# A change to a kernel

A Trainium2 kernel in Tile. Each change is traced through the code before it is run; then its result is given, and at the end why.

## The inputs

From the reference program:

~~~python
D_MODEL = 1024
BATCH = 1
SEQ = 256
DEPTH = 2
CHUNK = 64
HEAD_DIM = 128
MIX_WIDTH = D_MODEL
RET_WIDTH = MIX_WIDTH // 2
SB_WIDTH = MIX_WIDTH - RET_WIDTH
N_RET_HEADS = RET_WIDTH // HEAD_DIM
N_SB_HEADS = SB_WIDTH // HEAD_DIM
D_FF = ((8 * D_MODEL // 3 + 255) // 256) * 256
SB_BLOCK = 128
ROPE_BASE = 10000.0
EPS = 1e-6
IN_WIDTHS = (RET_WIDTH, RET_WIDTH, RET_WIDTH, RET_WIDTH, SB_WIDTH, SB_WIDTH, SB_WIDTH)
IN_WIDTH = sum(IN_WIDTHS)
IN_SPLITS = tuple(int(c) for c in np.cumsum(IN_WIDTHS)[:-1])
GRID_W = 64
CTX_LEN = 256
N_MOD = 9
D_FF_2 = int(math.ceil(8 * D_MODEL / 3 / 128)) * 128
FFN_RES = 0.5
NEG_INF = -1e30
A_WIDTH = D_MODEL // 4
A_HEADS = 4
A_HEAD_DIM = A_WIDTH // A_HEADS
CHUNK_2 = 128
B_WIDTH = D_MODEL // 2
B_HEADS = 4
B_V_DIM = B_WIDTH // B_HEADS
B_QK_DIM = B_V_DIM // 2
C_WIDTH = D_MODEL // 4
C_HEAD_DIM = 64
C_HEADS = C_WIDTH // C_HEAD_DIM
C_KV_HEADS = 2
C_GROUP = C_HEADS // C_KV_HEADS
WINDOW = 128
BLK = 128
W_UV_A = 2 * A_WIDTH
def setup_inputs(seed=0):
    out = dict(first_inputs(seed))
    for name, value in second_inputs(seed + 1).items():
        if name != "x":
            out[name + "_2"] = value
    return out
def setup_inputs(seed=0):
    import zlib
    import numpy as np
    out = dict(_drawn_inputs(seed))
    spreads = {}
    factors = {'ret_norm_g': 5.776,
     'sb_norm_g': 3.325,
     'norm2_g': 3.087,
     'final_g': 2.813,
     'norm_pre_2': 4.546,
     'norm_post_2': 5.186,
     'gmlp_v_gain_2': 25.357,
     'gmlp_b_s_2': 73.425,
     'diff_subln_2': 200.0,
     'swa_sink_2': 8.0}
    for name, (base, spread) in spreads.items():
        noise = np.random.default_rng([zlib.crc32(name.encode()), seed]).standard_normal(out[name].shape)
        drawn = base * np.exp(spread * noise) if base else spread * noise
        out[name] = __import__('jax').numpy.asarray(drawn.astype(out[name].dtype))
    for name, factor in factors.items():
        out[name] = (out[name] * factor).astype(out[name].dtype)
    return out
~~~

## The kernel

This version passes the check below. Parts that the changes do not touch are left out, as marked.

~~~python
import math
import inspect
from contextlib import ExitStack
import numpy as np
import concourse.bass as bass
import concourse.tile as tile
from concourse import mybir
from concourse._compat import with_exitstack
F32 = mybir.dt.float32
F32R = mybir.dt.float32r
I32 = mybir.dt.int32
AF = mybir.ActivationFunctionType
# ... lines 13 to 15 left out
P = 128
D = 1024
S = 256
KT = D // P
DEPTH = 2
DFF = 2816
NJ = DFF // P
EPS = 1e-6
# ... lines 24 to 26 left out
GW = 1024
R_SLOTS = 5
RAW_SLOTS = 4
# ... lines 30 to 35 stand in the diff
MP0 = 2
CLS_H = 0.5
CLS_T = 0.5
# ... lines 39 to 47 left out
PR_H = 0
# ... lines 49 to 51 left out
L_TR = -3500.0
# ... lines 53 to 125 left out
CLASS = {"part": 3, "head": CLS_H, "tr": CLS_T, "post": CLS_P, "row_last": CLS_R, "row_add": CLS_A, "rfac": CLS_F,
# ... lines 127 to 129 left out
class Meter:
    def __init__(self):
        self.free = {"v": 0.0, "a": 0.0, "pe": 0.0}
        self.at, self.last = 0.0, None
        self.act_set = None
        self.spawned = []
    def op(self, e, ns):
        at = self.at if e == self.last else self.at + LATENCY[self.last]
        self.at = self.free[e] = max(at, self.free[e]) + ns
        self.last = e
# ... lines 140 to 145 stand in the diff
        n = 1
        for d in args[1 if op == "tensor_reduce" else 0].shape[1:]:
            n *= d
        aps = sum(1 for a in list(args[2:]) + [kw.get(x) for x in ("bias", "scale", "accum_out")]
                  if a is not None and hasattr(a, "shape"))
# ... lines 151 to 156 left out
        if self.name == "a":
            if op == "activation" and args[2].name in ACT_SET and ACT_SET[args[2].name] != self.meter.act_set:
                self.meter.act_set = ACT_SET[args[2].name]
                self.meter.op("a", 1283.0)
# ... lines 161 to 166 left out
    def __getattr__(self, op):
        f = getattr(self.eng, op)
        if op == "dma_start":
            return f
        def go(*args, **kw):
# ... lines 172 to 177 stand in the diff
        self.pe = PE_NS.get(kind, 0)
        self.banks = BANKS.get(kind, 1) if self.pe else 0
        self.start = self.done = None
        self.cls = CLASS.get(kind, 1)
        self.first = False
        self.keep = 0
        self.frees = 0
        self.live = 0
        self.end = 0.0
class Tail:
    def __init__(self, gen, unit, at, last, n):
        self.gen, self.unit, self.at, self.last, self.n = gen, unit, at, last, n
        self.after(next(gen))
# ... lines 191 to 196 stand in the diff
        super().__init__()
        self.name, self.prio = name, prio
    def add(self, kind, fn, grans=(), deps=()):
        u = Unit(kind, fn, tuple(grans), tuple(deps), self)
        for g in u.grans:
            g.left += 1
        self.append(u)
        return u
def run(streams, grans, r_slots, raw_slots, load, split, meter):
    for i, g in enumerate(grans):
# ... lines 207 to 210 left out
    free = meter.free
# ... lines 212 to 223 left out
        at = 0.0
# ... lines 225 to 229 left out
    def runway():
        w = 0.0
        seen = set()
        for s in streams:
            for u in s[pos[s]:pos[s] + 24]:
# ... lines 235 to 238 left out
                if any(d.start is None and d not in seen for d, _ in u.deps):
# ... lines 240 to 243 left out
    def finish(u):
        nonlocal banks
        u.done = u.end
        banks += u.banks - u.keep + u.frees
        if u.first:
            for _ in range(raw_slots):
                issue(0.0)
    def add_tail(gen, u, at, last):
        nonlocal n_tail
        n_tail += 1
        tails.append(Tail(gen, u, at, last, n_tail))
        if u is not None:
            u.live += 1
    def take_spawned(u):
        todo, meter.spawned = meter.spawned, []
# ... lines 259 to 265 stand in the diff
        take_spawned(u)
        if nxt is not None:
            x.after(nxt)
            return
        tails.remove(x)
        if u is None:
            if x.n_piece % 2 == 1:
                ready_at.append(x.at + LATENCY[x.last])
# ... lines 274 to 278 left out
        if u.live == 0:
            finish(u)
    while True:
        best = None
        jobs = []
        for s in streams:
# ... lines 285 to 305 left out
            if best is None or (at, s.prio) < best[:2]:
                best = (at, s.prio, u)
        i, p = divmod(piece, 2)
        cls_w = 2
        at_w = None
        if i < len(grans) and i < len(raw_at) and (i < r_slots or grans[i - r_slots].free is not None):
            at_w = raw_at[i] if i < r_slots else max(raw_at[i], grans[i - r_slots].free)
        if at_w is not None or any(x.unit is None for x in tails):
            n = len(ready_at)
            left = 4 - (piece - 2 * n)
            if t + runway() - (max(free["v"], free["a"]) + left * SPLIT) < SLACK:
                cls_w = CLS_W
        if at_w is not None:
# ... lines 319 to 329 stand in the diff
            return
        if best is not None and (job is None or best[0] <= job[0]):
            at, _, u = best
# ... lines 333 to 337 left out
            meter.at, meter.last, free["pe"] = at, None, at
            f = u.fn()
            t = free["pe"] + 35.0
            if at < cold:
                t += min(t - at, (cold - at) / 2)
            meter.at = max(meter.at, t)
            for g in u.grans:
                g.start = at
                g.left -= 1
                if g.left == 0:
                    g.free = t
# ... lines 349 to 355 left out
        b, cls, at, u, x = job
# ... lines 357 to 377 left out
def tile_two_blocks(ctx: ExitStack, tc, io, out):
    nc = tc.nc
    meter = Meter()
    V, A = Engine(nc.vector, "v", meter), Engine(nc.scalar, "a", meter)
# ... lines 382 to 385 left out
    hl_p = ctx.enter_context(tc.tile_pool(name="hl_p", bufs=R_SLOTS))
    wk = ctx.enter_context(tc.tile_pool(name="wk", bufs=1))
    sm = ctx.enter_context(tc.tile_pool(name="sm", bufs=4))
    ps_mm = ctx.enter_context(tc.tile_pool(name="ps_mm", bufs=8, space=PSUM))
# ... lines 390 to 392 left out
    dr = ctx.enter_context(tc.tile_pool(name="dr", bufs=1, space=bass.MemoryType.DRAM))
    res = [wk.tile([P, 2, D], F32, name=f"res{c}") for c in range(2)]
    X, H = 0, 1
    vecs = cpool.tile([P, 306], F32, name="vecs")
    V_N1, V_N2, V_RET, V_SB, V_SUB = 0, 16, 32, 40, 48
    V_C, V_PRE, V_POST, V_BM = 50, 66, 114, 162
    sc = cpool.tile([P, 2, KT], F32, name="sc")
    modt = [cpool.tile([P, 2, 72], F32, name=f"modt{l}") for l in range(DEPTH)]
    gain = [[cpool.tile([P, 3, KT], F32, name=f"gain{l}{c}") for c in range(2)] for l in range(DEPTH)]
    coefd = [dr.tile([48, P], F32, name=f"coefd{l}") for l in range(DEPTH)]
    lamt = cpool.tile([P, DEPTH], F32, name="lamt")
    sinkt = cpool.tile([P, DEPTH, 4], F32, name="sinkt")
    subg = cpool.tile([P, DEPTH], F32, name="subg")
    ytile = [None, None]
    otile = [None, None]
    fo = [None, None]
    ssq = [None, None]
    u_half = {}
    ctab = [None, None]
    def t2k(shape, name):
        return wk.tile(shape, F32, tag="t2k", name=name, bufs=4)
    def t1k(shape, name):
        return wk.tile(shape, F32, tag="t1k", name=name, bufs=3)
# ... lines 416 to 425 left out
    def mm3(ps, lh, ll, rh, rl, first, last):
        PE.matmul(ps, lh, rh, start=first, stop=False)
        PE.matmul(ps, lh, rl, start=False, stop=False)
        PE.matmul(ps, ll, rh, start=False, stop=last)
    def proj(ps, gs, y):
        for k in range(KT):
            for m, g in enumerate(gs):
                mm3(ps[:, m, :], wsl(g, 0, k, 0, P), wsl(g, 1, k, 0, P), y[:, 0, k, :], y[:, 1, k, :],
                    k == 0 and m == 0, k == KT - 1 and m == 1)
    def proj_t(ps, gp, y):
        for b in range(2):
            for k in range(KT):
                g = gp[k // 4]
                mm3(ps[:, b, :], y[:, 0, k, b * P:(b + 1) * P], y[:, 1, k, b * P:(b + 1) * P],
# ... lines 440 to 453 stand in the diff
                V.scalar_tensor_tensor(y, a, 1.5, y, op0=ALU.add, op1=ALU.mult)
        return y
# ... lines 456 to 462 stand in the diff
                      start=True, stop=True)
    def sq_piece(c, b, e, src):
        if b == 0 and e == 0:
            ssq[c] = sm.tile([P, 2, 2], F32, tag=f"ssq{c}", name="ssq", bufs=2)
# ... lines 467 to 476 stand in the diff
    def tail_of(*stages):
        def gen():
            for eng, fn in stages:
# ... lines 480 to 500 stand in the diff
                    ytile[c] = wk.tile([P, 2, KT, S], F32R, tag=f"y{c}", name=f"y{c}")
                y, z = ytile[c], box["z"]
                ps = mm_ps([P, 2, S], "mm_y")
                for j in range(2):
                    k = 2 * i + j
                    for b in range(2):
                        PE.transpose(ps[:, j, b * P:(b + 1) * P], z[:, b, k * P:(k + 1) * P], ident)
                def tail():
                    ks = [(2 * i + j, ps[:, j, :]) for j in range(2)]
                    yield A
                    for k, q in ks:
                        if shift_of is None:
                            A.activation(y[:, 0, k, :], q, AF.Copy, scale=gain_of(k))
                        else:
                            A.activation(y[:, 0, k, :], q, AF.Identity, bias=shift_of(k), scale=gain_of(k))
                    yield V
                    if shift_of is None:
                        for k, q in ks:
                            V.scalar_tensor_tensor(y[:, 1, k, :], q, gain_of(k), y[:, 0, k, :],
                                                   op0=ALU.mult, op1=ALU.subtract)
                        return
                    t = [t1k([P, S], "t") for _ in range(2)]
                    for (k, q), t_ in zip(ks, t):
                        V.scalar_tensor_tensor(t_, q, gain_of(k), y[:, 0, k, :], op0=ALU.mult, op1=ALU.subtract)
                    for (k, q), t_ in zip(ks, t):
# ... lines 526 to 532 stand in the diff
        return u
    def pre_raw(gain_of, deps_lo, deps_hi, keep):
        box = {}
        def tr(i):
            def fn():
                if i == 0:
                    ytile[X] = wk.tile([P, 2, KT, S], F32R, tag="y0", name="y0")
                y = ytile[X]
                ps = mm_ps([P, 2, S], "mm_y")
                for j in range(2):
                    for b in range(2):
                        PE.transpose(ps[:, j, b * P:(b + 1) * P], res[X][:, b, (2 * i + j) * P:(2 * i + j + 1) * P],
                                     ident)
                def tail():
                    ks = [(2 * i + j, ps[:, j, :]) for j in range(2)]
                    yield A
                    for k, q in ks:
                        A.activation(y[:, 0, k, :], q, AF.Copy, scale=gain_of(k))
                    yield V
                    for k, q in ks:
                        V.scalar_tensor_tensor(y[:, 1, k, :], q, gain_of(k), y[:, 0, k, :],
                                               op0=ALU.mult, op1=ALU.subtract)
                return tail
            return fn
# ... lines 557 to 563 stand in the diff
            bcast(ps, box["r"])
            def tail():
                yield A
                w = wk.tile([P, 3, S], F32, tag=keep, name="rfac")
                box["rb"], box["cos"], box["sin"] = w[:, 0], w[:, 1], w[:, 2]
                A.copy(w[:, 0], ps[:, :S])
                yield V
                if keep == "B0":
                    V.tensor_mul(w[:, 1:3], T1["rope1"].rearrange("p (c n) -> p c n", c=2),
                                 w[:, 0:1].to_broadcast([P, 2, S]))
# ... lines 574 to 604 stand in the diff
                    if mode == "sb":
                        t = wk.tile([P, 2, D], F32, tag=f"A{c}", name=f"fo{c}")
                        fo[c] = [[t[:, x, y * 512:(y + 1) * 512] for y in range(2)] for x in range(2)]
                    else:
                        fo[c] = [[None, None], [None, None]]
                if mode == "sb":
                    ps = mm_ps([P, 512], "mm_r")
                else:
                    if first:
                        fo[c][b][e] = mm_ps([P, 512], "mm_f")
                    ps = fo[c][b][e]
                op, cl = (True, True) if mode == "sb" else (first, last)
                for k in range(2):
                    xh, xl = (t[:, b * P:(b + 1) * P] for t in src_of(k))
                    mm3(ps, xh, xl, wsl(gp[e], 0, k, 0, 512), wsl(gp[e], 1, k, 0, 512),
                        op and k == 0, cl and k == 1)
                def tail():
                    if mode == "sb":
                        if first:
                            yield A
                            A.copy(fo[c][b][e], ps)
                        else:
                            yield V
                            V.tensor_add(fo[c][b][e], fo[c][b][e], ps)
# ... lines 629 to 641 stand in the diff
            u.banks = int(first or mode == "sb")
            u.keep = int(first and mode != "sb")
            u.frees = int(last and mode == "res")
# ... lines 645 to 651 stand in the diff
            def fn():
                y = ytile[c]
                ps = mm_ps([P, 2, S], "mm_c")
                proj(ps, (gg[j], gu[j]), y)
                def tail():
                    if fac is None:
                        yield A
                        sg = t1k([P, S], "sg")
                        A.activation(sg, ps[:, 0, :], AF.Silu)
                        yield V
                        V.tensor_mul(sg, sg, ps[:, 1, :])
                    else:
                        yield V, fac["u"]
                        gu_ = t2k([P, 2, S], "gu")
                        sg = gu_[:, 0]
                        V.tensor_mul(gu_, ps, fac["rb"].unsqueeze(1).to_broadcast([P, 2, S]))
                        yield A
                        A.activation(sg, sg, AF.Silu)
                        yield V
                        V.tensor_mul(sg, sg, gu_[:, 1])
                    yield A
                    if j == 0:
                        abox["t"] = wk.tile([P, 4, 2, S], F32R, tag=f"B{c}", name=f"a{c}")
                    hl = abox["t"][:, j % 4]
                    A.copy(hl[:, 0, :], sg)
                    yield V
                    V.tensor_sub(hl[:, 1, :], sg, hl[:, 0, :])
                    abox[j] = hl
                return tail
            cols[j] = st.add("col", fn, grans=[gg[j], gu[j]], deps=dep if j == 0 else ())
            pace.append(cols[j])
        def row(s):
            def src(k):
# ... lines 685 to 691 stand in the diff
                row(j // 2 - 1)
        return row(NJ // 2 - 1)
    def load_m(ap, n):
# ... lines 695 to 698 left out
    def load_rows(ap, n):
        return [[Gran(ap[i * GC:(i + 1) * GC, 512 * e:512 * (e + 1)].rearrange("(k p) n -> p k n", p=P), "row")
                 for e in range(2)] for i in range(n)]
# ... lines 702 to 704 left out
    sx = Stream("x", 2)
    sh = Stream("h", PR_H)
# ... lines 707 to 711 left out
    pace0, pace1 = [], []
# ... lines 713 to 748 left out
        ps = at_ps([P, 512], "at_v")
# ... lines 750 to 752 left out
        ps = at_ps([P, 512], "at_v")
        n = [(16, 50), (66, 96), (162, 72), (234, 72)]
        for r, (at, m) in zip(tok["rows"], n):
# ... lines 756 to 762 left out
        V.tensor_reduce(sl, pr, axis=AX.X, op=ALU.add)
# ... lines 764 to 771 left out
    u.first = True
    u_s1 = sx.add("start1", start1)
    u_s2 = sat.add("start2", start2, deps=[(u_s1, 25000.0)])
    mod_done = {}
    totals = {}
    def mod_units(l, lo, hi, pace, after, buffers):
# ... lines 778 to 786 left out
            def fn():
                if g == g0 and c == 0:
                    M["raw"], M["acc"] = buffers()
                    for n in range(len(M["raw"])):
                        load(g + n)
                r = M["raw"][g % len(M["raw"])]
                if k == 0:
                    V.tensor_scalar_mul(M["acc"][i % 2][c], r, sc[:, c, k:k + 1])
                else:
                    V.scalar_tensor_tensor(M["acc"][i % 2][c], r, sc[:, c, k:k + 1], M["acc"][i % 2][c],
                                           op0=ALU.mult, op1=ALU.add)
                if c == 1:
                    load(g + len(M["raw"]))
            return fn
        def total(i, c, e):
            def fn():
                ps = mm_ps([P, 4, P], "mm_t")
                m = modt[l][:, c, 8 * i + 4 * e:8 * i + 4 * e + 4]
                for j in range(4):
                    PE.transpose(ps[:, j, :], M["acc"][i % 2][c][:, (4 * e + j) * P:(4 * e + j + 1) * P], ident)
                def tail():
                    yield V
                    V.tensor_reduce(m, ps, axis=AX.X, op=ALU.add)
                    at = V_BM + 72 * l + 8 * i + 4 * e
                    V.tensor_add(m, m, vecs[:, at:at + 4])
                return tail
            return fn
        def fin(j):
            cf = sm.tile([P, 2, KT], F32, tag="cf", name="cf", bufs=1)
            pre = vecs[:, V_PRE + (l * 3 + j) * 8:V_PRE + (l * 3 + j) * 8 + 8]
            post = vecs[:, V_POST + (l * 3 + j) * 8:V_POST + (l * 3 + j) * 8 + 8]
# ... lines 818 to 836 left out
        for g in range(g0, g1):
            i, k = divmod(g, 8)
            dep = ([(u_part, MGAP)] if g > g0 else [(pace, 0.0)]) + after
# ... lines 840 to 850 left out
    def mgain(l, c, j):
        return lambda k: gain[l][c][:, j, k:k + 1]
    def mshift(l, c, j):
        return lambda k: modt[l][:, c, 24 * j + k:24 * j + k + 1]
# ... lines 855 to 860 left out
    def block1_layer(l, dep):
        gw = load_mix(io["w_in"][l], IN1 // GC, (4, 5, 12, 13))
        B = {}
# ... lines 864 to 873 left out
        u, fac = pre_raw(lambda k: vecs[:, V_N1 + 8 * l + k:V_N1 + 8 * l + k + 1], *dep, "B0")
        first = [(u, L_TR)]
        ev = {}
        def rope(name, gi):
            def fn():
                ps = mm_ps([P, 2, S], "mm_c")
                proj(ps, gw[gi], ytile[X])
                def tail():
                    yield V, fac["u"]
                    hb = gi % 2
                    dst = B[name][:, 2 * hb:2 * hb + 2, :]
                    t2 = t2k([P, 2, S], "rt")
                    cos = fac["cos"].unsqueeze(1).to_broadcast([P, 2, S])
                    V.tensor_mul(dst, ps, cos)
                    for a, b in ((0, 64), (64, 0)):
                        sn = fac["sin"][b:b + 64].unsqueeze(1).to_broadcast([64, 2, S])
                        V.tensor_mul(t2[a:a + 64], ps[b:b + 64], sn)
                    V.tensor_add(dst, dst, t2)
                return tail
            return fn
        def plain(name, gi, scale):
            def fn():
                if gi == 10:
                    alloc1()
                ps = mm_ps([P, 2, S], "mm_c")
                proj(ps, gw[gi], ytile[X])
                def tail():
                    yield V, fac["u"]
                    hb = gi % 2
                    dst = B[name][:, 2 * hb:2 * hb + 2, :]
                    rb = fac["rb"].unsqueeze(1).to_broadcast([P, 2, S])
                    if scale != 1.0:
                        V.scalar_tensor_tensor(dst, ps, scale, rb, op0=ALU.mult, op1=ALU.mult)
                    else:
                        V.tensor_mul(dst, ps, rb)
                    if name == "rg":
                        yield A
                        A.activation(dst, dst, AF.Silu)
                return tail
            return fn
        def tokm(name, gi):
            def fn():
                ps = mm_ps([P, 2, GC], "mm_c")
                proj_t(ps, gw[gi], ytile[X])
                def tail():
                    yield A, fac["u"]
                    hb = gi % 2
                    for b in range(2):
                        A.mul(B[name][:, b, hb * GC:(hb + 1) * GC], ps[:, b, :], fac["r"][:, b:b + 1])
                return tail
            return fn
        order = [(plain("sk", 10, 1.0), 10, "sk0"), (plain("sq", 8, 128 ** -0.5), 8, "sq0"),
# ... lines 926 to 930 left out
        for fn, gi, nm in order:
            ev[nm] = sx.add("rope1" if nm[:2] in ("rk", "rq") else "proj", fn, grans=gw[gi], deps=first)
            first = ()
# ... lines 934 to 940 left out
        for h in range(4):
# ... lines 942 to 959 left out
            def r3(h=h):
                ps = at_ps([P, 512], "at_m")
                PE.matmul(ps[:, :S], T1["sb1"][:, C_ONED:C_ONED + P], B["ro"][:, h, :], start=True, stop=True)
                def tail():
# ... lines 964 to 966 left out
                    A.activation(B["rq2"][:, h, :], B["ro"][:, h, :], AF.Square)
                return tail
            ret.append((r1, r2, r3))
        def head_stats(src, name):
            def f():
                ps = st_ps("st_h")
                for h in range(4):
                    for b in range(2):
                        PE.matmul(ps[:, 2 * h + b:2 * h + b + 1], B[src][:, h, b * P:(b + 1) * P], onec[:, 0:1],
# ... lines 976 to 982 stand in the diff
        for h in range(4):
            def s1(h=h):
                ps = at_ps([P, 512], "at_z")
                scores(ps, B["sk"], B["sq"], h)
                def tail():
                    yield A
                    if h % 2 == 0:
                        B["zz"] = wk.tile([P, 2, 384], F32, tag="p", name="z", bufs=3)
                    z = B["zz"][:, h % 2, :]
                    e = t2k([P, 384], "e")
                    A.copy(z, ps[:, :384])
                    A.activation(e, ps[:, :384], AF.Abs)
                    A.activation(e, e, AF.Exp, scale=-1.0)
                    A.activation(e, e, AF.Ln, bias=1.0)
                    yield V
                    sp = t2k([P, 384], "sp")
# ... lines 999 to 1072 left out
        def sdep(part, h):
            i = h // 2
            return [[(ev[f"sk{i}"], 0.0), (ev[f"sq{i}"], 0.0)], [], [(ev[f"sv{i}"], 0.0)]][part]
# ... lines 1076 to 1079 left out
        us = sat.add("hstat", head_stats("sq2", "srs"), deps=[(u, 0.0)])
        usa = sat.add("happly", sapply, deps=[(us, 0.0)])
# ... lines 1082 to 1084 left out
        go = load_rows(io["w_out"][l], 4)
        for n_, i in enumerate((2, 3, 0, 1)):
            dep = [(ura, 0.0)] if i == 0 else ([(usa, 0.0)] if i == 2 else ())
# ... lines 1088 to 1094 stand in the diff
                ctab[X] = wk.tile([P, D], F32, tag="coef0", name="fing")
# ... lines 1096 to 1116 stand in the diff
        return [t[:, x, :] for t in r for x in range(2)], [[a[:, x, 0, :], a[:, x, 1, :]] for x in range(2)]
    def mod_buf2():
        r = wk.tile([P, 2, D], F32, tag="k2", name="modraw")
        r2 = [wk.tile([P, D], F32, tag="p", name="modraw", bufs=3) for _ in range(2)]
        a = wk.tile([P, 2, D], F32, tag="v2", name="modacc")
        a2 = [wk.tile([P, D], F32, tag="wt", name="modacc", bufs=2) for _ in range(2)]
        return [r[:, 0, :], r[:, 1, :]] + r2, [[a[:, 0, :], a[:, 1, :]], a2]
    mod_units(0, 0, 2, pace0[1], [(u_s2, 0.0)], mod_buf1)
    urk.deps += ((totals[0, 1], 0.0),)
    mod_units(0, 2, 4, pace0[23], [(u_s2, 0.0)], mod_buf1)
# ... lines 1127 to 1129 left out
    def open2():
        for b in range(2):
            for e in range(2):
                sq_piece(H, b, e, rpiece(H, b, e))
        C2["t"] = wk.tile([P, N_C2], F32, tag="c2", name="tab_c2")
        G.dma_start(C2["t"], io["tab_c2"])
    u_open = sh.add("start1", open2, deps=[(usa1, 0.0), (mod_done[0, 0], 0.0), (totals[0, 3], 0.0)])
    u_open.pe = u_open.banks = 0
    ORDER = [5, 6, 7, 8, 9, 2, 3, 4, 1, 0]
    def attn2(l, c, main, gw, kv_only, dep, kvdeps):
        B = {}
# ... lines 1141 to 1166 left out
        def step(name, fn, g, deps=(), after=None):
# ... lines 1168 to 1184 left out
        def roped(name, gi, dst_of, scale, nop, deps=()):
            box = {}
            def fn():
                if name == "kb0":
                    alloc()
                ps = colps(gi)
                def tail():
                    yield A
                    t = dst_of() if c == H else t2k([P, 2, S], "kr")
                    if scale == 1.0:
                        A.copy(t, ps)
                    else:
                        A.mul(t, ps, scale)
                    box["t"] = t
                return tail
# ... lines 1200 to 1203 left out
            def fn():
                ps = mm_ps([P, 2, GC], "mm_c")
                proj_t(ps, gw[7 + i], ytile[c])
                def tail():
                    yield A
                    A.copy(K2["v"][:, n0:n0 + 2, i * GC:(i + 1) * GC], ps)
                return tail
            step(f"vb{i}", fn, gw[7 + i])
        def kcvc():
            box = {}
            def fn():
                ps = colps(9)
                def tail():
                    yield A
                    t = t2k([P, 2, S], "kcr")
                    A.copy(t, ps)
                    box["t"] = t
                return tail
            def after():
# ... lines 1223 to 1227 left out
                def tail():
                    yield A
                    A.copy(K2["vc"][:, n0:n0 + 2, :].rearrange("p b n -> p (b n)"), ps[:, :S])
                    if c == X:
                        yield from rot()
# ... lines 1233 to 1237 left out
        def uvv():
            def fn():
                ps = mm_ps([P, 2, GC], "mm_c")
                proj_t(ps, gw[1], ytile[c])
                def tail():
                    yield A
                    vf = B["gv"]
                    A.activation(vf, ps, AF.Gelu_apprx_tanh)
                    yield V
                    v = vf.rearrange("p b n -> p (b n)").rearrange("p (a d) -> p a d", d=64)
                    q = t2k([P, 8, 64], "t2")
# ... lines 1249 to 1255 stand in the diff
                    V.tensor_mul(vf, vf, K2["vg"].unsqueeze(1).to_broadcast([P, 2, GC]))
                return tail
            step("v", fn, gw[1])
        def uvu():
            def fn():
                ps = colps(0)
                return tail_of((A, lambda: A.activation(B["gu"], ps, AF.Gelu_apprx_tanh)))
            step("u", fn, gw[0])
        roped("kb0", 5, lambda: K2["k"][:, 0:2, half], 1.0, 1, [dep] + ([(totals[l, 8], 0.0)] if c == H else kvdeps[:1]))
# ... lines 1265 to 1271 left out
        if c == H or l == DEPTH - 1:
            def layer_consts():
                ws = t2k([P, 4, P], "wsr")
                nc.sync.dma_start(ws, io["gmlp_w_s_2"][l].rearrange("h p q -> p h q"))
# ... lines 1276 to 1297 left out
        def ptile():
            return wk.tile([P, 2, 512], F32, tag="p", name="p", bufs=3)
        def small():
            return sm.tile([P, 8], F32, tag="sx", name="sx", bufs=5)
# ... lines 1302 to 1323 left out
        for h in range(4):
            for b in range(2):
# ... lines 1326 to 1349 left out
                def avf(h=h):
# ... lines 1351 to 1354 left out
                    def tail():
# ... lines 1356 to 1358 left out
                        A.activation(B["bq"], ps[:, :S], AF.Square)
                    return tail
                def bst(h=h):
                    if h == 0:
                        B["brv"] = sm.tile([P, 8], F32, tag=f"brv{c}", name="brv", bufs=1)
                    ps = st_ps("st_h")
                    for e in range(2):
                        PE.matmul(ps[:, e:e + 1], B["bq"][:, e * P:(e + 1) * P], onec[:, 0:1], start=True, stop=True)
                    def tail():
# ... lines 1368 to 1374 stand in the diff
                              (avf, [(ev["vb0"], 0.0), (ev["vb1"], 0.0)], bst) if b == 1 else None))
        for v in range(2):
            for g in range(2):
                for b in range(2):
                    hh = v * 2 + g
                    def sc(v=v, g=g, b=b, hh=hh):
# ... lines 1381 to 1383 left out
                        def tail():
# ... lines 1385 to 1390 left out
                            yield from soft([(p, ps, x)], sinkt[:, l, hh:hh + 1])
# ... lines 1392 to 1424 left out
                    V.tensor_add(t[:, i], ps[:, i], K2["bs"][:, i, :].unsqueeze(1).to_broadcast([P, 2, P]))
                tf = t.rearrange("p i b n -> p i (b n)")
                V.tensor_mul(tf, tf, B["gu"])
# ... lines 1428 to 1450 left out
        post = []
        last = ub = None
        for i in range(len(items)):
# ... lines 1454 to 1457 left out
            todo, post = post, []
# ... lines 1459 to 1476 left out
        while post:
            todo, post = post, []
# ... lines 1479 to 1481 left out
    def own_end(f, nc_, nr):
        gg, gu, gd = f
        own = []
        def new(g):
            own.append(Gran(g.ap, g.kind))
            return own[-1]
        r = [list(gg), list(gu), [list(q) for q in gd]]
        for j in range(NJ):
            if j >= NJ - nc_:
                r[0][j], r[1][j] = new(gg[j]), new(gu[j])
            for s in ([j // 2 - 1] if j >= 3 and j % 2 == 1 else []) + ([NJ // 2 - 1] if j == NJ - 1 else []):
                if s >= NJ // 2 - nr:
                    r[2][s] = [new(g) for g in gd[s]]
        gd[-1][1].then = own
        return r
    def own_start(fh, fx, n):
        own = []
        for j in range(n):
            for i in range(2):
                fx[i][j] = Gran(fh[i][j].ap, "m")
# ... lines 1502 to 1508 stand in the diff
        f0 = (load_m(io["ffn_w_gate_2"][l, 0], NJ), load_m(io["ffn_w_up_2"][l, 0], NJ),
              load_rows(io["ffn_w_down_2"][l, 0], 11))
        gw = load_mix(io["w_in_2"][l], 10, (1, 7, 8))
        qcw = io["w_in_2"][l][:, 4 * GC:5 * GC].rearrange("(k p) (v g d) -> p k v g d", p=P, v=2, g=2)
        gw[4] = [Gran([qcw[:, :, v, g, :] for v in range(2)], "m") for g in range(2)]
        go = [load_rows(io["w_out_2"][l], 4) for _ in range(2)]
        f1 = (load_m(io["ffn_w_gate_2"][l, 1], NJ), load_m(io["ffn_w_up_2"][l, 1], NJ),
              load_rows(io["ffn_w_down_2"][l, 1], 11))
        ff = {H: (f0, f1), X: (own_end(f0, OWN_C, OWN_R), f1 if last else own_end(f1, OWN_C, OWN_R))}
        go_x = [g for i in (1, 2, 0, 3) for g in go[X][i]]
        if last:
            pass
        else:
            (f1[1][OWN_A - 1] if OWN_A else go[H][3][1]).then += go_x
            own_start(f1, ff[X][1], OWN_A + OWN_B)
# ... lines 1524 to 1536 stand in the diff
            od, ev = attn2(l, c, main, gw, last and c == H, (u, L_TR), kvdeps)
            if c == H:
# ... lines 1539 to 1541 left out
            for n_, i in enumerate((1, 2, 0, 3)):
                def src(k, i=i, c=c):
                    o = otile[c]
# ... lines 1545 to 1565 stand in the diff
                    if g.idx is None:
                        g.idx = len(seen)
                        seen.append(g)
    def load(i):
# ... lines 1570 to 1572 left out
        if isinstance(g.ap, list):
            for e, ap in enumerate(g.ap):
# ... lines 1575 to 1595 left out
def kernel(**inputs):
# ... lines 1597 to 1602 left out
    arrays, io = {}, {}
    tabs = const_tables()
    for name in _INS + list(tabs):
        a = tabs[name] if name in tabs else _np.ascontiguousarray(inputs[name])
        arrays[f"in_{name}_dram"] = a
        io[name] = nc.dram_tensor(f"in_{name}_dram", a.shape, _mybir.dt.from_np(a.dtype), kind="ExternalInput").ap()
# ... lines 1609 to 1613 left out
~~~

## The check

Each version is built for the chip and then run in the instruction-level simulator with its race detector on. The run must end, and the outputs must be finite and agree with the reference within bounds. A version can fail by a data race, a semaphore race, a deadlock, NaN or inf, wrong values, a read of memory that it has not written, or a refusal by the build. The simulator fills memory that was never written with NaN and refuses most reads of bytes that still belong to an earlier tile. Tile gives a tile its slot at its first write; tiles of one tag take their slots in the order in which the code first writes them, while other ready work may be reordered; a deadlock over slots is found when the kernel is built. The race detector takes semaphore waits and drains, with what follows from them, as order. Queue order serves between TensorE's matmuls and transposes, except in the row-tile case below; on another engine it does not order a compute instruction's write after an earlier compute instruction's read, whatever the distance. It also counts as data races, when nothing orders them, two engines on one PSUM bank and 32-partition quadrant, reads included; two matmuls from different row tiles of one tiling mode into one bank and quadrant; and two Pool instructions in which different Q7 cores both read or both write the same 16 partitions, the cores being counted from each operand's start partition. A wait on an engine's compute instruction covers its earlier compute instructions. Most reads of SBUF or PSUM bytes last written under another tensor's name are refused, padding included.

## Change 1, to the kernel above

~~~diff
--- before.py
+++ after.py
@@ -30,6 +30,8 @@
 SLACK = 2500.0
 SPLIT = 620.0
 CLS_W = 0
+CHAIN = 130.0
+BONUS = 150.0
 DIST = 2
 XMODE = "ps"
 MGAP = 0.0
@@ -140,6 +142,7 @@
     def spawn(self, gen):
         self.spawned.append((gen, self.at, self.last))
 class Engine:
+    chained = False
     def __init__(self, eng, name, meter):
         self.eng, self.name, self.meter = eng, name, meter
     def ns(self, op, args, kw):
@@ -172,6 +175,8 @@
             self.meter.op(self.name, self.ns(op, args, kw))
             return f(*args, **kw)
         return go
+class Chained:
+    name, chained = "v", True
 class Unit:
     def __init__(self, kind, fn, grans, deps, stream):
         self.kind, self.fn, self.grans, self.deps, self.stream = kind, fn, grans, deps, stream
@@ -191,6 +196,7 @@
     def after(self, y):
         e, self.dep = y if isinstance(y, tuple) else (y, None)
         self.eng = e.name
+        self.chained = e.chained
 class Stream(list):
     __hash__ = object.__hash__
     def __init__(self, name, prio):
@@ -259,7 +265,7 @@
         for gen, at, last in todo:
             add_tail(gen, u, at, last)
     def advance(x):
-        meter.at, meter.last = x.at, x.last
+        meter.at, meter.last = x.at + (CHAIN if x.chained and x.last == "v" else 0.0), x.last
         nxt = next(x.gen, None)
         x.at, x.last = meter.at, meter.last
         u = x.unit
@@ -319,11 +325,14 @@
             jobs.append((max(at_w, free["a"]), cls_w, at_w, None, None))
         for x in tails:
             at = x.at if x.eng == x.last else x.at + LATENCY[x.last]
+            if x.chained and x.last == "v":
+                at += CHAIN
             if x.dep is not None:
                 if x.dep.done is None:
                     continue
                 at = max(at, x.dep.done)
-            jobs.append((max(at, free[x.eng]), cls_w if x.unit is None else x.unit.cls, x.at, x.unit, x))
+            b = max(at, free[x.eng]) - (BONUS if x.chained else 0.0)
+            jobs.append((b, cls_w if x.unit is None else x.unit.cls, x.at, x.unit, x))
         job = min(jobs, key=lambda j: j[:3]) if jobs else None
         if job is None and best is None:
             assert all(pos[s] == len(s) for s in streams), [(s.name, pos[s], len(s)) for s in streams]
@@ -440,14 +449,18 @@
                     wsl(g, 0, k % 4, 0, GC), wsl(g, 1, k % 4, 0, GC), k == 0, k == KT - 1)
     def rsqrt_small(v):
         n = v.shape[1]
-        t = sm.tile([P, 2, 8], F32, tag="rs_t", name="rs_t")[:, :, :n]
+        t = sm.tile([P, 2, 8], F32, tag="rs_t", name="rs_t", bufs=6)[:, :, :n]
         y, w = t[:, 0, :], t[:, 1, :]
         a = sm.tile([P, 8], F32, tag="rs_a", name="rs_a")[:, :n]
+        yield Chained
         V.tensor_scalar(y.bitcast(I32), v.bitcast(I32), -0.5, float(0x5F3759DF),
                         op0=ALU.mult, op1=ALU.add)
+        yield Chained
         V.scalar_tensor_tensor(w, y, -0.5, v, op0=ALU.mult, op1=ALU.mult)
         for i in range(3):
+            yield Chained
             V.tensor_mul(a, y, w)
+            yield Chained
             if i < 2:
                 V.scalar_tensor_tensor(t, a.unsqueeze(1).to_broadcast([P, 2, n]), 1.5, t, op0=ALU.add, op1=ALU.mult)
             else:
@@ -456,7 +469,7 @@
     def rstd_from(ps, n, inv):
         v = sm.tile([P, 8], F32, tag="rs_v", name="rs_v")[:, :n]
         V.tensor_scalar(v, ps, inv, EPS, op0=ALU.mult, op1=ALU.add)
-        return rsqrt_small(v)
+        return (yield from rsqrt_small(v))
     def bcast(rb, y):
         for j in range(y.shape[1]):
             PE.matmul(rb[:, j * P:(j + 1) * P], y[:, j:j + 1].to_broadcast([P, P]), ident,
@@ -467,10 +480,10 @@
         A.activation(t2k([P, 512], "sq"), src, AF.Square, scale=D ** -0.5, accum_out=ssq[c][:, e, b:b + 1])
     def rpiece(c, b, e):
         return res[c][:, b, e * 512:(e + 1) * 512]
-    def rstd_tok(c):
-        v = sm.tile([P, 8], F32, tag="rs_v", name="rs_v")[:, :2]
-        V.scalar_tensor_tensor(v, ssq[c][:, 0, :], EPS, ssq[c][:, 1, :], op0=ALU.add, op1=ALU.add)
-        return rsqrt_small(v)
+    def rstd_tok(c, b=0, n=2):
+        v = sm.tile([P, 8], F32, tag="rs_v", name="rs_v")[:, :n]
+        V.scalar_tensor_tensor(v, ssq[c][:, 0, b:b + n], EPS, ssq[c][:, 1, b:b + n], op0=ALU.add, op1=ALU.add)
+        return (yield from rsqrt_small(v))
     def sq_tail(c, b, e, src):
         yield A
         sq_piece(c, b, e, src)
@@ -480,21 +493,23 @@
                 yield eng
                 fn()
         return gen()
-    def pre_units(st, c, gain_of, shift_of, deps):
+    def pre_units(st, c, gain_of, shift_of, of, deps):
         box = {}
-        def head():
-            yield V
-            r = rstd_tok(c)
-            z = wk.tile([P, 2, D], F32, tag=f"A{c}", name=f"z{c}")
-            box["z"] = z
-            def second():
-                yield A
-                for e in range(2):
-                    A.mul(z[:, 1, e * 512:(e + 1) * 512], rpiece(c, 1, e), r[:, 1:2])
-            meter.spawn(second())
-            for e in range(2):
-                V.tensor_scalar_mul(z[:, 0, e * 512:(e + 1) * 512], rpiece(c, 0, e), r[:, 0:1])
-        u = st.add("head", head, deps=deps)
+        def head(b):
+            def fn():
+                yield V, of[b]
+                r = yield from rstd_tok(c, b, 1)
+                if "z" not in box:
+                    box["z"] = wk.tile([P, 2, D], F32, tag=f"A{c}", name=f"z{c}")
+                z = box["z"]
+                def second():
+                    yield A
+                    A.mul(z[:, b, 512:], rpiece(c, b, 1), r)
+                meter.spawn(second())
+                yield V
+                V.tensor_scalar_mul(z[:, b, :512], rpiece(c, b, 0), r)
+            return fn
+        us = [st.add("head", head(b), deps=deps) for b in range(2)]
         def tr(i):
             def fn():
                 if i == 0:
@@ -526,7 +541,7 @@
                         V.tensor_scalar_add(y[:, 1, k, :], t_, shift_of(k))
                 return tail
             return fn
-        d = [(u, 0.0)]
+        d = [(u, 0.0) for u in us]
         for i in range(4):
             u = st.add("tr", tr(i), deps=d)
             d = ()
@@ -557,7 +572,8 @@
         for i in range(4):
             u = sx.add("tr", tr(i), deps=deps_hi if i == 2 else deps_lo if i == 0 else ())
         def factors():
-            box["r"] = rstd_tok(X)
+            yield V
+            box["r"] = yield from rstd_tok(X)
         uf = sat.add("rfac", factors, deps=[(u, 0.0)])
         def spread():
             ps = st_ps("st_rb")
@@ -574,31 +590,34 @@
             return tail
         box["u"] = sat.add("rbc", spread, deps=[(uf, 0.0)])
         return u, box
-    def post_units(st, c, mode, deps):
-        def fn():
-            yield V
-            r = rstd_tok(c)
-            for n in range(4):
+    def post_units(st, c, mode, u, final=False):
+        def post(b):
+            def fn():
                 yield V
-                b, e = divmod(n, 2)
-                f = fo[c][b][e]
-                if n >= 2:
-                    V.tensor_mul(f, f, ctab[c][:, e * 512:(e + 1) * 512])
-                V.scalar_tensor_tensor(rpiece(c, b, e), f, r[:, b:b + 1], rpiece(c, b, e),
-                                       op0=ALU.mult, op1=ALU.add)
-                meter.spawn(sq_tail(c, b, e, rpiece(c, b, e)))
-        u = st.add("post", fn, deps=deps)
-        u.frees = 4 if mode == "ps" else 0
-        return u
+                r = yield from rstd_tok(c, b, 1)
+                for e in range(2):
+                    yield V
+                    V.scalar_tensor_tensor(rpiece(c, b, e), fo[c][b][e], r, rpiece(c, b, e),
+                                           op0=ALU.mult, op1=ALU.add)
+                    if not final:
+                        meter.spawn(sq_tail(c, b, e, rpiece(c, b, e)))
+                if final:
+                    nc.sync.dma_start(out[0, b * P:(b + 1) * P, :], res[X][:, b, :])
+            return fn
+        us = []
+        for b, d in enumerate((u_half[c], u)):
+            us.append(st.add("post", post(b), deps=[(d, 0.0)]))
+            us[b].frees = 2 if mode == "ps" else 0
+        return us
     def coef_unit(st, l, c, j):
         def fn():
             ctab[c] = wk.tile([P, D], F32, tag=f"coef{c}", name=f"coef{c}")
             r = (2 * j + c) * 8
             G.dma_start(ctab[c], coefd[l][r:r + 8, :].rearrange("k p -> (k p)").unsqueeze(0).to_broadcast([P, D]))
         st.add("none", fn, deps=[(mod_done[l, j], 0.0)])
-    def row_units(st, c, gp, src_of, first, last, mode, deps):
+    def row_units(st, c, gp, src_of, first, last, mode, deps, by_token=True):
         u = None
-        order = ((0, 0), (0, 1), (1, 0), (1, 1)) if last and mode != "res" else ((0, 0), (1, 0), (0, 1), (1, 1))
+        order = ((0, 0), (0, 1), (1, 0), (1, 1)) if last and by_token else ((0, 0), (1, 0), (0, 1), (1, 1))
         for n_, (b, e) in enumerate(order):
             def fn(b=b, e=e, n_=n_):
                 if first and n_ == 0:
@@ -629,13 +648,19 @@
                     elif mode == "res" and last:
                         yield V
                         V.tensor_add(rpiece(c, b, e), rpiece(c, b, e), ps)
-                    if last:
+                    if not last:
+                        return
+                    f = rpiece(c, b, e) if mode == "res" else fo[c][b][e]
+                    if mode == "res" or n_ < 3:
                         yield A
-                        sq_piece(c, b, e, rpiece(c, b, e) if mode == "res" else fo[c][b][e])
-                        if mode != "res" and 1 <= n_ < 3:
-                            yield V
-                            f = fo[c][0][n_ - 1]
-                            V.tensor_mul(f, f, ctab[c][:, (n_ - 1) * 512:n_ * 512])
+                        sq_piece(c, b, e, f)
+                    if mode != "res":
+                        yield V
+                        t = f
+                        if n_ == 3:
+                            meter.spawn(sq_tail(c, b, e, f))
+                            fo[c][b][e] = t = t2k([P, 512], "ft")
+                        V.tensor_mul(t, f, ctab[c][:, e * 512:(e + 1) * 512])
                 return tail if mode == "sb" or last else None
             kind = "row_last" if last else "row_add" if mode == "sb" else "row"
             u = st.add(kind, fn, grans=[gp[e]], deps=deps if n_ == 0 else ())
@@ -645,7 +670,7 @@
             if last and n_ == 1:
                 u_half[c] = u
         return u
-    def ffn(st, c, gg, gu, gd, mode, dep, pace, fac=None):
+    def ffn(st, c, gg, gu, gd, mode, dep, pace, fac=None, by_token=True):
         abox = {}
         cols = {}
         def col(j):
@@ -685,7 +710,7 @@
                 t = abox[2 * s + k]
                 return t[:, 0, :], t[:, 1, :]
             return row_units(st, c, gd[s], src, s == 0, s == NJ // 2 - 1, mode,
-                             [(cols[2 * s + 1], 0.0)])
+                             [(cols[2 * s + 1], 0.0)], by_token)
         for j in range(NJ):
             col(j)
             if j >= 3 and j % 2 == 1:
@@ -976,7 +1001,7 @@
                                   start=True, stop=True)
                 def tail():
                     yield V
-                    B[name] = rstd_from(ps[:, :8], 8, 1.0 / P)
+                    B[name] = yield from rstd_from(ps[:, :8], 8, 1.0 / P)
                 return tail
             return f
         sbu = []
@@ -1088,7 +1113,7 @@
             def src(k, i=i):
                 o = otile[X]
                 return o[:, 0, 2 * i + k, :], o[:, 1, 2 * i + k, :]
-            u = row_units(sx, X, go[i], src, n_ == 0, n_ == 3, "res", dep)
+            u = row_units(sx, X, go[i], src, n_ == 0, n_ == 3, "res", dep, False)
         u, fac2 = pre_raw(lambda k: vecs[:, V_N2 + 8 * l + k:V_N2 + 8 * l + k + 1], [(u_half[X], 0.0)], [(u, 0.0)], "A0")
         if l == DEPTH - 1:
             def fg():
@@ -1096,21 +1121,22 @@
                 G.dma_start(ctab[X], io["final_g"].unsqueeze(0).to_broadcast([P, D]))
             sx.add("none", fg)
         u = ffn(sx, X, load_m(io["w_gate"][l], NJ), load_m(io["w_up"][l], NJ),
-                load_rows(io["w_down"][l], 11), "res", [(u, L_TR)], pace0, fac2)
+                load_rows(io["w_down"][l], 11), "res", [(u, L_TR)], pace0, fac2, l == DEPTH - 1)
         return ([(u_half[X], 0.0)], [(u, 0.0)]), usa, ev["sk0"]
     dep = [(u_s1, 0.0)], [(u_s1, 0.0)]
     for l in range(DEPTH):
         dep, usa1, urk = block1_layer(l, dep)
-    def fin_norm():
-        yield V
-        r = rstd_tok(X)
-        for b in range(2):
+    def fin_norm(b):
+        def fn():
+            yield V
+            r = yield from rstd_tok(X, b, 1)
             for e in range(2):
                 yield V
-                V.scalar_tensor_tensor(rpiece(X, b, e), rpiece(X, b, e), r[:, b:b + 1],
+                V.scalar_tensor_tensor(rpiece(X, b, e), rpiece(X, b, e), r,
                                        ctab[X][:, e * 512:(e + 1) * 512], op0=ALU.mult, op1=ALU.mult)
                 meter.spawn(sq_tail(X, b, e, rpiece(X, b, e)))
-    u_fin = sx.add("fin_norm", fin_norm, deps=dep[1])
+        return fn
+    u_fin = [sx.add("fin_norm", fin_norm(b), deps=dep[b]) for b in range(2)]
     def mod_buf1():
         a = wk.tile([P, 2, 2, D], F32, tag="y1", name="modacc")
         r = [wk.tile([P, 2, D], F32, tag=t, name="modraw") for t in ("k2", "v2")]
@@ -1249,7 +1275,7 @@
                     V.tensor_mul(q, v, v)
                     ss = sm.tile([P, 8], F32, tag="gss", name="gss", bufs=2)
                     V.tensor_reduce(ss, q, axis=AX.X, op=ALU.add)
-                    r = rstd_from(ss, 8, 1.0 / 64)
+                    r = yield from rstd_from(ss, 8, 1.0 / 64)
                     yield V
                     V.tensor_mul(v, v, r.unsqueeze(2).to_broadcast([P, 8, 64]))
                     yield V
@@ -1368,7 +1394,7 @@
                         yield V
                         V.tensor_scalar(B["brv"][:, 2 * h:2 * h + 2], ps[:, 0:2], 1.0 / P, EPS, op0=ALU.mult, op1=ALU.add)
                         if h == 3:
-                            B["brs"] = rsqrt_small(B["brv"])
+                            B["brs"] = yield from rsqrt_small(B["brv"])
                     return tail
                 d = [(ev[f"kb{h // 2}"], 0.0), (ev[f"qb{h // 2}"], 0.0)]
                 items.append(("sc2", sc, d, (tr, trp),
@@ -1502,7 +1528,7 @@
                 own.append(fx[i][j])
         if n:
             fh[1][n - 1].then += own
-    cur = {X: [(u_fin, 0.0)], H: [(u_open, 0.0)]}
+    cur = {X: u_fin, H: [u_open, u_open]}
     pace = {}
     for l in range(DEPTH):
         last = l == DEPTH - 1
@@ -1524,13 +1550,13 @@
         hev = None
         for c, main in ((H, sh), (X, sx)):
             mode = "sb" if c == H else XMODE
-            u = pre_units(main, c, mgain(l, c, 0), mshift(l, c, 0), cur[c] + [(mod_done[l, 0], 0.0)])
+            u = pre_units(main, c, mgain(l, c, 0), mshift(l, c, 0), cur[c], [(mod_done[l, 0], 0.0)])
             coef_unit(main, l, c, 0)
             u = ffn(main, c, *ff[c][0], mode, [(u, L_TR)] + (dep[1] if c == H and l == 0 else []), pace.setdefault((l, c, 0), []))
             if c == H:
                 mod_units(l, 4, 9, pace[l, H, 0][MP0], [], mod_buf2)
-            u = post_units(main, c, mode, [(u, 0.0)])
-            u = pre_units(main, c, mgain(l, c, 1), mshift(l, c, 1), [(u, 0.0), (mod_done[l, 1], 0.0)])
+            u = post_units(main, c, mode, u)
+            u = pre_units(main, c, mgain(l, c, 1), mshift(l, c, 1), u, [(mod_done[l, 1], 0.0)])
             kvdeps = [] if c == H else [(hev[k], 0.0) for k in ("kb0", "kb1", "kcvc", "vb1")]
             if not (last and c == H):
                 coef_unit(main, l, c, 1)
@@ -1545,21 +1571,16 @@
                     return o[:, 0, 2 * i + k, :], o[:, 1, 2 * i + k, :]
                 u = row_units(main, c, go[c][i], src, n_ == 0, n_ == 3, "ps", [od[i]])
             att_end[l, c] = od[3][0]
-            u = post_units(main, c, "ps", [(u, 0.0)])
-            u = pre_units(main, c, mgain(l, c, 2), mshift(l, c, 2), [(u, 0.0), (mod_done[l, 2], 0.0)])
+            u = post_units(main, c, "ps", u)
+            u = pre_units(main, c, mgain(l, c, 2), mshift(l, c, 2), u, [(mod_done[l, 2], 0.0)])
             coef_unit(main, l, c, 2)
             u = ffn(main, c, *ff[c][1], "ps" if last else mode, [(u, L_TR)], pace.setdefault((l, c, 1), []))
-            u = post_units(main, c, "ps" if last else mode, [(u, 0.0)])
-            cur[c] = [(u, 0.0)]
+            cur[c] = post_units(main, c, "ps" if last else mode, u, last)
         if l == 0:
             mod_units(1, 0, 4, pace[0, H, 1][MP0], [(att_end[0, X], 0.0)], mod_buf2)
-    def finish():
-        for b in range(2):
-            nc.sync.dma_start(out[0, b * P:(b + 1) * P, :], res[X][:, b, :])
-    sx.add("none", finish, deps=cur[X])
     raws = {}
     seen = []
-    for st in (sx[:sx.index(u_fin)], sh, sx):
+    for st in (sx[:sx.index(u_fin[0])], sh, sx):
         for u in st:
             for g in u.grans:
                 for g in [g] + g.then:
~~~

### Trace

1. The hunks, in order.
 - `CHAIN`, `BONUS`, `Engine.chained`, `class Chained`, `Tail.after`, `advance` and the job list: cost model only. They touch trace order and no memory.
 - `rsqrt_small`: becomes a generator; tag `rs_t` goes to 6 slots, while `rs_a` and `rs_v` stay on the pool's 4.
 - `rstd_from`, `rstd_tok(c, b, n)`: generators; `rstd_tok` reads columns `b:b+n` of `ssq[c]`.
 - `pre_units`: two `head(b)` units, each waiting on `of[b]` inside its tail; `z` is shared through `box`.
 - `factors`, `head_stats`, `uvv`, `bst`: take their result with `yield from`.
 - `post_units`: two `post(b)` units, waiting on `u_half[c]` and `u`; 2 bank frees each in mode "ps"; the output DMA moves here.
 - `row_units` and `ffn`: `by_token`; half 1's coefficient multiply moves from `post_units` into the last row's tails; the fourth piece goes to a `t2k` tile named "ft".
 - `fin_norm(b)`: two units; `u_fin` is a list; `finish` is gone.

2. Generators. Is any call left that would store a generator object instead of an AP? The old callers were `head`, `factors`, `post_units`, `fin_norm`, `head_stats`, `uvv`, `bst`, `rstd_from` and `rstd_tok`; each now has `yield from`. `factors` gained a leading `yield V`, so `next(gen)` in `Tail` obtains an engine first. Every printed caller is converted.

3. Operands. `V.tensor_scalar_mul(z[:, b, :512], rpiece(c, b, 0), r)` takes r of shape [P, 1], since `n` is 1; before it was `r[:, 0:1]` of a [P, 2] tile. `t` for n = 1 is [P, 2, 1], and `a.unsqueeze(1).to_broadcast([P, 2, 1])` fits. `V.tensor_mul(t, f, ctab...)` reads at most one PSUM tensor, as the Trainium skill demands of a VectorE instruction, and writes fp32 to PSUM or SBUF. All are legal.

4. Row order and `u_half`. With `by_token`, the order is (0,0), (0,1), (1,0), (1,1), so n_ = 1 closes token half 0 and n_ = 3 closes half 1. For `w_out` in block 1, `False` keeps (0,0), (1,0), (0,1), (1,1), as `pre_raw`'s `deps_lo` wants columns 0..511 of both halves. The last layer's `w_down` gets True, and `u_fin` uses `dep[b]` = (u_half, u). The pairing is right.

5. "ft". Can it be read before it is written, or its PSUM bank released too early? The fourth tail runs `meter.spawn(sq_tail(c, b, e, f))`, sets `fo[c][b][e] = t`, then multiplies into t. The spawned tail keeps f, the unscaled piece. `add_tail(gen, u, ...)` raises `u.live`, so `u` is done only after both. `post(1)` waits on `u`. ScalarE and VectorE both read f in one bank, and Tile orders any such pair of two engines within a tensor. This closes. The freed-bank count, 2 + 2, equals the old 4.

6. `coef{c}`, one slot. Its last reads are now in the row tails. The next `coef_unit` stands after the `tr` units, which wait on both heads, which wait on the posts, which wait on the rows. No stale table is read.

7. `rs_t`. Returned results hold a slot until their consumers have run: `fac["r"]`, `B["srs"]`, `brs`. Each norm phase now allocates two tiles where it had one, and the count went from 4 to 6. Whether more than six overlap depends on schedule lines left out; not settled here.

8. `ssq`. Every reader and writer goes through the name `ssq[c]` at trace time:
 `if b == 0 and e == 0:`
 `ssq[c] = sm.tile([P, 2, 2], F32, tag=f"ssq{c}", name="ssq", bufs=2)`
 So any square of piece (0,0) rebinds the name to a new tile. The row tails fill tile S1: columns [e, 0] from n_ = 0, 1 and [e, 1] from n_ = 2, 3. The old `post_units` ran a single `rstd_tok(c)` that read both columns before its first `sq_tail`. Now `post(0)` reads column 0 of S1 and then spawns `sq_tail(c, 0, 0, ...)`, which rebinds `ssq[c]` to S2. `post(1)` evaluates `ssq[c][:, 0, 1:2]` only when its own tail is advanced. Does anything make it read before the rebind?

9. Dependencies. `post(1)` waits on `u`, the row's end, and stands after `post(0)` in its stream. Nothing makes `post(0)`'s `sq_tail` wait for `post(1)`'s read, and no handle to S1 is captured. The order therefore rests on the simulated clock alone.

10. The clock. `post(0)` cannot start before row n_ = 3 has been issued, because its stream runs in order; call the end of those matmuls t0. Its tail is ten small VectorE steps: one in `rstd_tok`, two to start the root, six in the loop, and the first large operation of 512 columns. Nine steps with `CHAIN = 130.0` between them come to roughly 2 µs or more; the large fp32 operation is about 0.7 µs by the skill's (N+151)/0.96. The rebinding square is thus traced near t0 + 3 µs. The fourth row tail needs a multiply and a square, so `u.done` falls near t0 + 2 µs. With nothing else running, `post(1)` reads S1 in time, by about 1 µs.

11. With the other stream running. `post(1)` needs `u.done`, so at t0 + 35 ns it is not a candidate, and a ready unit of the other stream is taken by `best[0] <= job[0]`. A `col` unit there has 8 × 2 × 3 = 48 matmuls of 256 columns; at 2.4 GHz that is about 5 µs, and `t = free["pe"] + 35.0` moves to about t0 + 5 µs. A unit's start presumably is at least t, since `t` is set from it; the lines that compute it (285 to 305) are left out. If so, `post(1)` would start at t0 + 5 µs, and all tail jobs before that time would be traced first, including `post(0)`'s square at t0 + 3 µs. `ssq[c]` would then be S2.

12. The result. `post(1)` reads S2[:, 0, 1] and S2[:, 1, 1]. The writers of these columns are `post(1)`'s own later squares, so at that read S2 holds only what `post(0)` wrote in column 0. S2's slot is one of two reused `ssq{c}` slots, so the bytes are an earlier tile's, or never written. The simulator refuses such a read.

13. `fin_norm(0)` and `fin_norm(1)` share the same form: `meter.spawn(sq_tail(X, b, e, ...))` for (0,0) rebinds before the second unit is bound to have read the row's sums. The heads are safe: the next rebind comes only with a later row's squares, after `tr`.

14. Output DMA. `final` sends `res[X][:, b, :]` in `post(b)` after both updates of that half; Tile orders it. For c = H in the last layer this `post_units` call must not run with `last`; lines 1539 to 1541 are left out and may skip it, as the old code's H branch suggests.

15. Weighing. The certain defect in dataflow is the shared name `ssq[c]`, replaced by half 0 while half 1 still needs the old tile. Whether it bites depends on trace order. Two streams are interleaved so that one fills the PE while the other normalises, over several post phases each, and one phase with a 5 µs unit between is enough. The unprinted start rule could keep the order intact on every phase, which leaves a real chance of passing. The slot count of step 7 is a lesser risk, of deadlock. The forecast is a refused read of an unwritten part of the new `ssq` tile.

Verdict before the run: it reads memory that it has not written, or goes out of bounds (chance of passing: 40 in 100).

### Result

The version read memory that it had not written, or went out of bounds.

~~~text
RuntimeError: Attempt to read data for sbuf tensor ssq_7308 (id: 645) accessed memory that's potentially conflicting with
  - ssq_5051 (line 479, id: 442)
~~~

## Trying a fix

Steps 8 to 12 found it: `ssq_7308` (id 645) is the rebound tile S2, and `ssq_5051` (id 442, line 479) the earlier tile whose bytes remain in its slot. Separate tiles per token half also cover `fin_norm` and row n_ = 3's late square, which a handle taken by `post(1)` would miss.

~~~diff
--- before.py
+++ after.py
@@ -416,5 +416,5 @@
     otile = [None, None]
     fo = [None, None]
-    ssq = [None, None]
+    ssq = [[None, None], [None, None]]
     u_half = {}
     ctab = [None, None]
@@ -476,12 +476,14 @@
                       start=True, stop=True)
     def sq_piece(c, b, e, src):
-        if b == 0 and e == 0:
-            ssq[c] = sm.tile([P, 2, 2], F32, tag=f"ssq{c}", name="ssq", bufs=2)
-        A.activation(t2k([P, 512], "sq"), src, AF.Square, scale=D ** -0.5, accum_out=ssq[c][:, e, b:b + 1])
+        if e == 0:
+            ssq[c][b] = sm.tile([P, 2], F32, tag=f"ssq{c}{b}", name="ssq", bufs=1)
+        A.activation(t2k([P, 512], "sq"), src, AF.Square, scale=D ** -0.5, accum_out=ssq[c][b][:, e:e + 1])
     def rpiece(c, b, e):
         return res[c][:, b, e * 512:(e + 1) * 512]
     def rstd_tok(c, b=0, n=2):
         v = sm.tile([P, 8], F32, tag="rs_v", name="rs_v")[:, :n]
-        V.scalar_tensor_tensor(v, ssq[c][:, 0, b:b + n], EPS, ssq[c][:, 1, b:b + n], op0=ALU.add, op1=ALU.add)
+        for j in range(n):
+            s = ssq[c][b + j]
+            V.scalar_tensor_tensor(v[:, j:j + 1], s[:, 0:1], EPS, s[:, 1:2], op0=ALU.add, op1=ALU.add)
         return (yield from rsqrt_small(v))
     def sq_tail(c, b, e, src):
~~~

Each half is now rebound only by its own e = 0 square, and `post(b)` or `fin_norm(b)` spawns that after its own read. Four tags of one slot replace two tags of two, so the slot count stays four. Risks: a left-out line that uses `ssq` as one tile or squares e = 1 first, and the slots of `rs_v`, `rs_a` and `rs_t` under a schedule that `factors` shifts by one small operation. These are likely small. Chance of passing: 77 in 100.

The patched version passed the check.

The pass confirms that the shared `ssq[c]` was the fault; the patched version was not run on a chip. The patch cures it: the splits of the heads, of `post` and of `fin_norm` stay. With `bufs=1`, a half's new sums must wait for the last read of its old ones, so the second slot is given up; `bufs=2` per half is another choice. Where left-out lines use `ssq`, the forecast guessed. The slot count was not tested alone.

## Why change 1 failed

The deciding rule, that most reads of bytes which still belong to an earlier tile are refused, comes from the check. The message does not name the reader; a half-1 `post` or `fin_norm` is likely.

The rebinding line also stands in the kernel that passed. There one unit read both columns in a single `rstd_tok` before its first `sq_tail`. By the code, a chip would scale half 1 by stale sums (not run).

The trace in hindsight. Steps 8, 9 and 12 decided it. Step 6 is false at "Its last reads are now in the row tails": `fin_norm` also reads `ctab[X]`, though its table is still safe because the heads wait on `u_fin`. Step 10 is false at "ten small VectorE steps": its own list gives 1 + 2 + 6 = 9 small and one large. Steps 10 and 11 rest on guessed times and left-out lines. The 48 matmuls recount correctly; 256 / 2.4 ns each gives about 5.1 µs. The build completed, so step 7's doubt about a slot deadlock is settled for this version. The patched version passes with `rs_t` still at 6 slots. Step 7 is also too wide at "Each norm phase now allocates two tiles": only the heads, `post` and `fin_norm` were split, while `factors`, `head_stats`, `uvv` and `bst` still allocate one.

To carry over. When one unit that reads a shared tile is split into two, check whether the first unit's follow-up work rebinds the Python name before the second unit looks it up.
